# A change to a kernel

A Trainium2 kernel in raw Bass. Each change is traced through the code before it is run; then its result is given, and at the end why.

## The inputs

From the reference program:

~~~python
D_MODEL = 1024
BATCH = 1
SEQ = 512
DEPTH = 2
GRID_W = 64
N_MEM = 256
EPS = 1e-6
POOL_WIDTH = D_MODEL // 2
POOL_GROUPS = 4
POOL_GROUP_W = POOL_WIDTH // POOL_GROUPS
POOL_WINDOWS = (2, 4, 8, 16)
MLA_HEADS = 8
MLA_NOPE = 64
MLA_ROPE = 32
MLA_V = 64
MLA_QK = MLA_NOPE + MLA_ROPE
Q_LORA = D_MODEL // 4
KV_LORA = D_MODEL // 8
ROPE_THETA = 10000.0
Q_BLOCK = 128
W_IN_EVEN = POOL_WIDTH + Q_LORA + KV_LORA + MLA_ROPE
MIX_EVEN = POOL_WIDTH + MLA_HEADS * MLA_V
NA_HEADS = 16
NA_HEAD_DIM = 64
NA_KH = 8
NA_KW = 16
NA_WIDTH = NA_HEADS * NA_HEAD_DIM
MEM_HEADS = 4
MEM_HEAD_DIM = D_MODEL // MEM_HEADS
D_FF = 4 * D_MODEL
CTX_LEN = 256
N_RET_HEADS = 4
RET_HEAD_DIM = 128
N_GLA_HEADS = 4
GLA_KEY_DIM = 64
GLA_VAL_DIM = 128
GLA_GATE_RANK = 16
GLA_GATE_NORM = 16.0
D_FF_2 = 4 * D_MODEL
CHUNK = 64
ROPE_BASE = 10000.0
LN2 = 0.6931471805599453
RET_W = N_RET_HEADS * RET_HEAD_DIM
GLA_K = N_GLA_HEADS * GLA_KEY_DIM
GLA_V = N_GLA_HEADS * GLA_VAL_DIM
MIX_W = RET_W + GLA_V
def setup_inputs(seed=0):
    out = dict(first_inputs(seed))
    for name, value in second_inputs(seed + 1).items():
        if name != "x":
            out[name + "_2"] = value
    return out
def setup_inputs(seed=0):
    import zlib
    import numpy as np
    out = dict(_drawn_inputs(seed))
    spreads = {}
    factors = {'mix_norm_g': 4.163,
     'xattn_norm_g': 8.0,
     'mem_q_g': 8.0,
     'mem_tok_norm_g': 8.0,
     'mem_k_g': 8.0,
     'pool_scale': 4.696,
     'q_lora_g': 8.0,
     'kv_lora_g': 8.0,
     'mla_q_g': 8.0,
     'mla_k_g': 8.0,
     'na_q_g': 8.0,
     'na_k_g': 8.0,
     'na_rpb': 7.082,
     'ctx_2': 2.776,
     'norm1_g_2': 8.0,
     'gla_gate_b_2': 8.0,
     'gla_norm_g_2': 28.604,
     'norm2_g_2': 8.0,
     'final_g_2': 7.203}
    for name, (base, spread) in spreads.items():
        noise = np.random.default_rng([zlib.crc32(name.encode()), seed]).standard_normal(out[name].shape)
        drawn = base * np.exp(spread * noise) if base else spread * noise
        out[name] = jnp.asarray(drawn.astype(out[name].dtype))
    for name, factor in factors.items():
        out[name] = (out[name] * factor).astype(out[name].dtype)
    return out
~~~

## The kernel

This version passes the check below. Parts that the changes do not touch are left out, as marked.

~~~python
from contextlib import ExitStack
import concourse.bass as bass
import numpy as np
from concourse import mybir
F = mybir.dt.float32
R = mybir.dt.float32r
ALU = mybir.AluOpType
ACT = mybir.ActivationFunctionType
AX = mybir.AxisListType.X
EPS = 1e-6
S, C, D = 512, 256, 1024
NEG = -1.0e30
# ... lines 13 to 27 left out
COFF, CN = {}, 0
# ... lines 29 to 34 left out
    def then_inc(self, *label):
        g = self.eng
        g.n += 1
        if self.ins is not None:
            self.ins.then_inc(g.sem, 1)
        g.name(label, g.sem, g.n)
# ... lines 41 to 43 left out
    def then_inc(self, sem, *label):
        g = self.eng
        g.sent[id(sem)] = g.sent.get(id(sem), 0) + 16
        if self.ins is not None:
            self.ins.then_inc(sem, 16)
        g.name(label, sem, g.sent[id(sem)])
# ... lines 50 to 58 left out
    def wait_ge(self, *label):
        if label and self.e is None:
            return
        sem, value = self.counts[label] if label else (self.sem, self.n)
        if self.seen.get(id(sem), 0) < value:
            self.seen[id(sem)] = value
            if self.e is not None:
                self.e.wait_ge(sem, value)
    def matmul(self, o, l, r, start, stop):
        return Issued(self, self.e and self.e.matmul(o, l, r, start=start, stop=stop, skip_group_check=True))
    def transpose(self, o, i, ident):
        return Issued(self, self.e and self.e.transpose(o, i, ident))
    def activation(self, o, i, f, **kw):
        return Issued(self, self.e and self.e.activation(o, i, f, **kw))
# ... lines 73 to 75 left out
    def tensor_tensor(self, o, a, b, op):
        return Issued(self, self.e and self.e.tensor_tensor(o, a, b, op))
    def tensor_scalar(self, o, a, s1, s2, op0, op1=None):
        if op1 is None:
            return Issued(self, self.e and self.e.tensor_scalar(o, a, s1, None, op0))
        return Issued(self, self.e and self.e.tensor_scalar(o, a, s1, s2, op0, op1))
    def scalar_tensor_tensor(self, o, a, s1, b, op0, op1):
        return Issued(self, self.e and self.e.scalar_tensor_tensor(out=o, in0=a, scalar=s1, in1=b, op0=op0, op1=op1))
# ... lines 84 to 103 left out
        self.bank, self.ps, self.t0, self.n, self.opens = bank, ps, t0, n, opens
# ... lines 105 to 107 left out
        self.m, self.c0, self.views = m, c0, views
# ... lines 109 to 118 left out
def program(nc, A, out):
# ... lines 120 to 184 left out
    SQ = [place([128, S]) for _ in range(2)]
# ... lines 186 to 194 left out
    P = [ctx.enter_context(nc.psum_tensor(f"ps{i}", [128, 512], F)) for i in range(8)]
    def cst(name, rows_=128, cols=None):
        o = COFF[name]
        w = dict(CSTS)[name] if cols is None else cols
        return CST[0:rows_, o:o + w]
# ... lines 200 to 209 left out
    def feat(i, ms, segs, c0s=None):
# ... lines 211 to 226 left out
        u.segs = segs
# ... lines 228 to 231 left out
        u.segs, n = segs, len(segs)
# ... lines 233 to 290 left out
        segs = both if l == 0 else lat
# ... lines 292 to 322 left out
    ar = Area(D1)
# ... lines 324 to 329 left out
    ar = Area(D1S)
# ... lines 331 to 333 left out
    E0.PT, E0.V = [ar([128, 4, S]) for _ in range(2)], ar([128, 4, 512])
    E0.R, E0.U, E0.U2 = [ar([128, S + 32]) for _ in range(4)], ar([128, S + 32]), ar([128, S + 32])
    E0.PW, E0.RQ, E0.RQS, E0.NRQ = ar([128, 4, 128]), ar([128, 64]), ar([128, 64]), ar([128, 64])
    ar = Area(pt, pt + 16384)
    E0.CQ, E0.CKV, E0.KR, E0.KSQ, E0.SN = ar([128, 2, S]), ar([128, S]), ar([128, S]), ar([128, S]), ar([128, S])
    E0.WKV = ar([128, 1024])
    ar = Area(HRbase := DYN, D1S)
# ... lines 341 to 345 left out
    ar = Area(D1S)
    O1 = Tiles()
    O1.M = place([128, 2, 8, S], R, ar.at)
    O1.Q, O1.K, O1.V = ar([128, 8, S]), ar([128, 8, S]), ar([128, 4, D])
    O1.SB = [ar([128, 4, 256]) for _ in range(2)]
    O1.PT = [ar([128, 2, S]) for _ in range(2)]
    O1.BT = [ar([128, 272]) for _ in range(2)]
    O1.BE = [ar([128, 512]) for _ in range(2)]
    O1.MASK, O1.RCOL = ar([128, 512]), ar([128, 4])
    O1.EPQ, O1.EPR = (O1.SB[i][:, 0:2, :].rearrange("p a b -> p (a b)") for i in range(2))
    ar = Area(D1S)
    MA = Tiles()
    MA.Q, MA.M = place([128, 8, S], F, ar.at), ar([128, 2, 8, S], R)
    MA.SB = [ar([128, 4, 256]) for _ in range(2)]
    MA.PT = [ar([128, 2, S]) for _ in range(2)]
    def ff_area(T, with_ada):
        ar = Area(DYN + 2 * 8 * T * 4)
        f = Tiles()
        f.HID = [ar([128, 2, 4, T], R) for _ in range(2)]
        if with_ada:
            f.ADA = [ar([128, 2048]) for _ in range(2)]
            f.ACC = [ar([128, 2, 256]) for _ in range(2)]
            f.ACH = [ar([128, 2, 512], R) for _ in range(2)]
            f.ROW = [ar([1, 512]) for _ in range(2)]
# ... lines 370 to 373 left out
    ar = Area(D1)
    CIN = [place([128, D], F, D1 + 49152 + 4096 * i) for i in range(2)]
    T = S + C
    ar = Area(D1)
    H = Tiles()
    H.Q, H.K, gqk = ar([128, 4, T]), ar([128, 4, T]), ar.at
    H.GQ, H.GK, H.MG = ar([128, 2, T]), ar([128, 2, T]), place([128, 4, T], F, gqk)
    H.RG = [place([128, S], F, ar.at + 2048 * i) for i in range(3)]
    H.KT = ar([128, 6, 256])
    H.GV, H.DT, H.UP, H.DEC = ar([128, 6, 512]), ar([33, T]), ar([33, 512]), ar([128, 2, 12])
# ... lines 384 to 392 stand in the diff
    ar = Area(YB + 8192, YB + 16384)
    H.CT, H.GS = ar([128, XR]), [ar([128, 256]) for _ in range(2)]
    ar = Area(HRbase, D1)
    XN = ar([128, 8, S])
    OT = [ar([128, D]) for _ in range(4)]
    RT, MT = ST4[0], ST4[1]
    def ret_tasks(l):
        out_ = []
        for h in range(4):
            out_ += [(h, i, 0, S, i == 0, i == 5) for i in range(6)]
            if l == 0:
                out_ += [(h, i, S, C, i == 4, i == 5) for i in (4, 5)]
        return out_
    def last_task(l, h, z):
        return [y for y, t in enumerate(ret_tasks(l)) if t[0] == h and int(t[2] > 0) == z][-1]
    def head_end(l, h):
        return [y for y, t in enumerate(ret_tasks(l)) if t[0] == h][-1]
    def segs_of(l):
        return both if l == 0 else lat
    def ret_units(l):
        tasks, out_ = ret_tasks(l), []
        steps = ([("var", 0, 2), ("end", 0, 4), ("var", 1, 4), ("end", 1, 6), ("half", 0, 6), ("half", 1, 7)] if l == 0 else
                 [("var", 0, 2), ("end", 0, 4)])
        for h in range(4):
            if h > 0:
                out_.append(("factors", h))
# ... lines 419 to 424 stand in the diff
        return out_ if l == 0 else out_[:-2] + [("half", 2, 0)] + out_[-2:] + [("half", 3, 0)]
    def out_bank(l, h, z):
        return 2 + z if l == 0 else 2 + h % 2
    def ret_bank(l, u):
# ... lines 429 to 435 left out
    def gla_units(l):
        n, out_ = len(gla_work(l)), [("gate", 0, y) for y in range(10)]
        sums = [("sum", x) for x in range(len(gla_sums(l)) + 1)]
        for d in range(2):
            out_ += [("cum", d, j) for j in range(2)] + [("kv", d, c, j) for c in (0, 4, 8) for j in range(2)]
            for y in range(max(n, 10 if d == 0 else 0)):
                if y < n:
                    out_.append(("work", d, y))
                if d == 0 and y < 10:
                    out_.append(("gate", 1, y))
                if d == 1 and y >= 8:
                    out_.append(sums.pop(0))
        return out_ + sums
    def gla_banks(l):
        seq, work = [], gla_work(l)
        for u in gla_units(l):
            if u[0] == "gate" and u[2] < 6:
                seq.append(("gx", u[1], u[2]))
            elif u[0] == "gate" and u[2] < 9:
                seq += [("gend", u[1], i) for i in two(u[2] - 6)]
            elif u[0] in ("cum", "kv"):
                seq += [(*u, z) for z in range(2)]
            elif u[0] == "work":
# ... lines 459 to 463 left out
    def mixed_units(l):
        r, g, out_, y = ret_units(l), gla_units(l), [], 0
# ... lines 466 to 484 left out
    def tensor(pe):
        free = {b: [] for b in range(8)}
        def opening(b):
            for label in free[b]:
                pe.wait_ge(*label)
# ... lines 490 to 493 left out
        def feature(u, x, ready_k, pairs=None):
            wv = weights(u)
            ss = [v.s for v in u.tiles[0].views]
            for pair in u.pairs if pairs is None else pairs:
                for kk in range(u.kc):
                    for label in ready_k(kk, ss):
                        pe.wait_ge(*label)
                    for t in pair:
                        for (a, b) in TERMS:
                            first, last = kk == 0 and (a, b) == (0, 0), kk == u.kc - 1 and (a, b) == (1, 0)
# ... lines 504 to 513 left out
        def tokens(u, x, ready_k):
            wv = weights(u)
            for t in u.tiles:
                v = t.views[0]
                for kk in range(8):
                    for label in ready_k(kk, [int(t.m > 3)]):
                        pe.wait_ge(*label)
                    for (a, b) in TERMS:
                        first, last = kk == 0 and (a, b) == (0, 0), kk == 7 and (a, b) == (1, 0)
# ... lines 523 to 527 left out
        def square_sum(key, bank, n, ks, buf, count=8):
            for k in ks:
                if k == 0:
                    opening(bank)
                pe.wait_ge("square", key, k)
                pe.matmul(P[bank][:, 0:n], cst("ones"), buf[k % 2][:, 0:n], k == 0, k == count - 1).then_inc(
                    "sumsq", key, k)
            free[bank] = [("rs", key)]
        def last_sums(key, segs):
            for s, n in segs:
# ... lines 538 to 540 left out
                for k in (6, 7):
                    pe.wait_ge("square", (key, s), k)
                    pe.matmul(P[6 + s][:, 0:n], cst("ones"), (SQ, SQC)[s][k % 2][:, 0:n], False, k == 7).then_inc("sumsq", (key, s), k)
# ... lines 544 to 563 left out
        def head_sum(key, bank, ones_, n, rows_, bufs):
            opening(bank)
            for j, b in enumerate(bufs):
                pe.wait_ge("hsq", key, j)
                pe.matmul(P[bank][0:rows_, 0:n], ones_, SQ[b][0:rows_, 0:n], j == 0, j == len(bufs) - 1).then_inc(
                    "hss", key, j)
            free[bank] = [("rs", key)]
        def attention(key, nh, nk, scores, sc_ready, sbanks, tbanks, vw, vm, dst, sb, pt, prep):
# ... lines 572 to 585 left out
            for h in range(-1, nh + 1):
                for q in range(4):
                    if h + 1 < nh:
                        for label in sc_ready(h + 1):
                            pe.wait_ge(*label)
# ... lines 591 to 597 left out
                    if h > 0 and q < vm:
                        g, m = h - 1, q
                        bk = 4 + (g + m) % 2
                        r0, r1, _ = dst(g, m)
# ... lines 602 to 635 left out
        def last_down(u, x, ready_k):
# ... lines 637 to 644 left out
            token_sums(SQ[0], ("square", ("fin", 0), 6), False, False).then_inc("sumsq", ("fin", 0), 6)
            token_sums(SQ[1], ("square", ("fin", 0), 7), False, True).then_inc("sumsq", ("fin", 0), 7)
            for i in range(4):
                out_transposes(1, i, (6, 7))
        def feed_forward(ff, tiles, x, ready_k, key, segs, l=None):
# ... lines 650 to 917 left out
    def hybrid_tensor(pe, l, feature, tokens, square_sum, opening, free, normed, project_out, feed_forward):
        nkey, segs, tasks = f"n1_{l}", segs_of(l), ret_tasks(l)
        x = normed(nkey)
        def turn(m):
# ... lines 922 to 927 left out
            pe.matmul(P[bk][:, :], cst("perm2d"), src, True, True).then_inc("rot", l, m)
# ... lines 929 to 956 left out
        def key_scores(y):
            h, i, q0, n, first, last = tasks[y]
# ... lines 959 to 962 left out
            pe.matmul(P[bk][:, 0:n], H.K[:, h, 128 * i:128 * i + 128], H.Q[:, h, q0:q0 + n], True, True).then_inc("rsc", l, y)
            free[bk] = [("decayed", l, y)]
        def values(y):
            h, i, q0, n, first, last = tasks[y]
# ... lines 967 to 972 left out
            pe.wait_ge("decayed", l, y)
            pe.matmul(P[ob][:, 0:n], H.V[:, i, 128 * h:128 * h + 128], SQ[y % 2][:, 0:n], first, last).then_inc("rpv", l, y)
            if last:
                free[ob] = [("square", ("fin", l, h, int(q0 > 0)), 0)]
        def ret(u):
# ... lines 978 to 983 left out
            elif u[0] == "var":
# ... lines 985 to 987 left out
                pe.wait_ge("square", ("fin", l, h, z), 0)
                pe.matmul(P[bk][:, 0:n], cst("ones"), RS[z][:, 0:n], True, True).then_inc("sumsq", ("fin", l, h, z), 0)
# ... lines 990 to 994 left out
        work = gla_work(l)
        def gate(d, y):
# ... lines 997 to 1002 left out
            elif y < 9:
                for i in two(y - 6):
# ... lines 1005 to 1007 left out
                    pe.matmul(P[bk][:, 0:256], cst(("GT", "LT")[d]), H.G[:, i, :], True, True).then_inc("gend", l, d, i)
                    free[bk] = [("gend_out", l, d, i)]
        def cum(d, j):
            for i in range(6):
# ... lines 1012 to 1017 left out
                if i in (3, 5):
                    ins.then_inc("cum", l, d, j, i // 4)
# ... lines 1020 to 1051 left out
        def gla(u):
            if u[0] == "gate":
                gate(*u[1:])
            elif u[0] == "cum":
                cum(*u[1:])
            elif u[0] == "kv":
                kv(*u[1:])
            elif u[0] == "work":
                d, y = u[1:]
                i, par = work[y]
# ... lines 1062 to 1064 left out
                if y + 1 < len(work):
# ... lines 1066 to 1078 left out
                                    H.GS[y % 2][:, 128 * j:128 * j + 128], False, j == 1)
                ins.then_inc("gout", l, d, i, par)
                free[ob] = [("gsum", l, d, i, par)]
            elif u[0] == "sum" and u[1] < len(gla_sums(l)):
                x, (h, z) = u[1], gla_sums(l)[u[1]]
# ... lines 1084 to 1090 stand in the diff
            if u[0] == "product":
                use = U.out2r[l][u[1] // 4]
                feature(use, H.RH, lambda kk, ss: [("clo", l, kk, s) for s in ss], [use.pairs[u[1] % 4]])
        key_scores(0)
        for mixer, u in mixed_units(l):
            {"ret": ret, "gla": gla, "out": out_half}[mixer](u)
        project_out(U.out2[l], HR2[:, :, 4:8, :], lambda kk, ss: [("clo", l, 4 + kk, s) for s in ss], f"n2_{l}", segs)
        feed_forward(U.ff2[l], FF2, HR2, normed(f"n2_{l}"), "n1_1" if l == 0 else "fin", segs)
    def scalar(act):
# ... lines 1100 to 1114 left out
        def square(j, src, n, rows_, label, *after):
# ... lines 1116 to 1119 left out
            act.activation(SQ[j][0:rows_, 0:n], src, ACT.Square).then_inc(*label)
        def squares_of(key, bufs, src, n, ks, after):
            for k in ks:
                if bufs is SQ:
                    square(k % 2, src[:, k, :], n, 128, ("square", key, k), after(k))
                    sq_free[k % 2] = ("sumsq", key, k)
                else:
# ... lines 1127 to 1129 left out
                    act.activation(bufs[k % 2][:, 0:n], src[:, k, :], ACT.Square).then_inc("square", key, k)
        def square_of(key, s, src, n, k, after):
# ... lines 1132 to 1141 left out
            act.activation(o[:, 0:n], src[:, k, :], ACT.Square).then_inc("square", (key, s), k)
# ... lines 1143 to 1146 left out
        def roots(items, inv_n):
            for (key, ps, rows_, r, label) in items:
                if rs_free[r] is not None:
                    act.wait_ge(*rs_free[r])
                act.wait_ge(*label)
                act.activation(RS[r][0:rows_, 0:ps.shape[-1]], ps, ACT.Ln, bias=EP[0:rows_, 0:1], scale=inv_n).then_inc(
                    "ln", key)
            for (key, ps, rows_, r, label) in items:
                act.wait_ge("ln", key)
                o = RS[r][0:rows_, 0:ps.shape[-1]]
                act.activation(o, o, ACT.Exp, scale=-0.5).then_inc("guess", key)
# ... lines 1158 to 1163 left out
        def norm(key, streams, hr, hr_free, cols=None, only=(0, 1), middle={}):
            for s, (ps, n, t0, sh) in enumerate(streams):
# ... lines 1166 to 1168 left out
                for label in hr_free:
                    act.wait_ge(*label)
# ... lines 1171 to 1191 left out
        def scaled_root(key, ps, r, free):
# ... lines 1193 to 1196 left out
            act.activation(RS[r][:, :], RS[r][:, :], ACT.Exp, scale=-0.5).then_inc("guess", key)
            rs_free[r] = free
        def raise_tile(key, gain, k, after, cols=None):
            act.wait_ge(*after)
            if cols is None:
                act.activation(HR1[:, 0, k, :], X[:, k, :], ACT.Copy, scale=vec(gain, k)).then_inc("nhi", key, k, 0)
            else:
# ... lines 1204 to 1206 left out
                act.activation(v, X[:, k, :], ACT.Copy, scale=vec(gain, k)).then_inc("nv", key, k, 0)
                act.wait_ge("nv", key, k, 0)
                act.activation(blocked(HR1[:, 0, k, :]), cols(v), ACT.Copy).then_inc("nhi", key, k, 0)
        def attention(key, nh, nk, sbanks, tbanks, scale, biased, vm, dst, out_hr, sb, pt, prep):
# ... lines 1211 to 1220 left out
            for h in range(-1, nh + 1):
                for q in range(4):
                    if h + 1 < nh:
# ... lines 1224 to 1227 left out
                        if biased:
                            act.activation(o, o, ACT.Exp, bias=st[:, 1:2], scale=1.0, accum_out=st[:, 2:3]).then_inc(
                                "exp", key, g, q)
                        else:
# ... lines 1232 to 1234 left out
                            act.activation(o, ps, ACT.Exp, bias=st[:, 1:2], scale=scale, accum_out=st[:, 2:3]).then_inc(
# ... lines 1236 to 1259 left out
        def feed_forward(ff, tiles, nkey, key, segs, streams, l=None):
            f1, f2 = ff
            at_t, step = [0], [0]
            if l is not None:
                act.activation(tiles.ONES[:, :], cst("ones"), ACT.Copy).then_inc("ones_r", l)
# ... lines 1265 to 1272 left out
            def first_products():
                s = step[0] - 1
                if l is not None and s in mod_first:
# ... lines 1276 to 1279 left out
                    for c in range(2):
                        act.activation(tiles.ACC[b % 2][:, c, :], tiles.ADA[b % 2][:, 0:256], ACT.Copy, scale=SIL[:, 0, c:c + 1]).then_inc(
# ... lines 1282 to 1292 left out
            def up_late(j):
                for u in f1[j]:
# ... lines 1295 to 1301 left out
                    for x, t in enumerate(u.tiles):
                        act.wait_ge("ev", u.n, t.m, 0)
                        act.activation(TMP[x][:, :], TMP[x][:, :], ACT.Square).then_inc("sqr", key, j, t.m, 0)
# ... lines 1305 to 1308 left out
            def up(j):
                if l is not None:
                    return up_late(j)
                for u in f1[j]:
                    start(u)
                    for t in u.tiles:
                        for z, v in enumerate(t.views):
# ... lines 1316 to 1324 left out
                            act.activation(tb, tb, ACT.Square).then_inc("sqr", key, j, t.m, v.s)
# ... lines 1326 to 1368 left out
        act.activation(LG[:, 0:16], vec("decay", 0, 16), ACT.Exp).then_inc("lg_exp")
        act.wait_ge("lg_1m")
        act.activation(LG[:, 32:48], LG[:, 16:32], ACT.Ln).then_inc("lg_ln")
        def x_squares(*ks):
            for k in ks:
# ... lines 1374 to 1377 left out
                act.activation(o[:, :], X[:, k, :], ACT.Square).then_inc("square", ("mix0", 0), k)
# ... lines 1379 to 1409 left out
        act.activation(E0.KSQ[64:96, :], u.tiles[1].views[0].ps[96:128, :], ACT.Square).then_inc("krsq")
# ... lines 1411 to 1426 left out
        for x, (kind, n) in enumerate(latent):
# ... lines 1428 to 1430 left out
            act.activation(squares[x % 4][:, :], ps, ACT.Square).then_inc("psq", x)
# ... lines 1432 to 1435 left out
        act.activation(E0.RQ[:, :], P[6][:, 0:64], ACT.Ln, bias=EP[:, 0:1], scale=1.0 / 96).then_inc("ln", "mlar")
        act.wait_ge("ln", "mlar")
        act.activation(E0.RQ[:, :], E0.RQ[:, :], ACT.Exp, scale=-0.5).then_inc("guess", "mlar")
        sq_free[0] = sq_free[1] = ("psum", 11)
        rs_free[0] = ("kf", 7)
        for i in (0, 2):
            act.wait_ge("val", i)
            act.activation(E0.V[:, i, :], P[latent_banks[i]][:, :], ACT.Copy).then_inc("val_out", i)
# ... lines 1444 to 1449 left out
        for h in range(-1, 9):
            for q in range(4):
                g = h + 1
                if g < 8:
# ... lines 1454 to 1457 left out
                    act.activation(E0.SB[g % 2][:, q, :], P[(4 * g + q) % 3][:, :], ACT.Exp, bias=st[:, 1:2],
                                   scale=E0.RQS[:, 16 * q + g:16 * q + g + 1], accum_out=st[:, 2:3]).then_inc("sfree", "mla", g, q)
# ... lines 1460 to 1467 left out
                if q == 0 and 3 <= h < 7:
                    m = h - 3
                    act.wait_ge("pmix", m)
                    act.activation(E0.M[:, 0, m, :], P[6][:, :], ACT.Copy, scale=vec("pool_s", m)).then_inc("mixed_hi", m)
# ... lines 1472 to 1511 left out
        for b, u in enumerate(U.na_v):
# ... lines 1513 to 1516 left out
            for t in u.tiles:
                if t.m // 2 % 2:
                    act.wait_ge(*ready(u, t))
                    act.wait_ge("rcol")
                    act.activation(O1.V[:, t.m, 256 * b:256 * b + 256], t.views[0].ps, ACT.Copy,
                                   scale=O1.RCOL[:, t.m:t.m + 1]).then_inc("ev", u.n, t.m, 0)
        act.wait_ge(*whole(U.na_v[3]))
        for h in range(-1, 17):
            for q in range(4):
                if h + 1 < 16:
# ... lines 1527 to 1529 left out
                    act.activation(o, o, ACT.Exp, bias=st[:, 0:1], scale=-1.0, accum_out=st[:, 2:3]).then_inc("exp", "na", g, q)
# ... lines 1531 to 1555 left out
        act.activation(RT[:, :], P[6][:, 0:4], ACT.Ln, bias=EP[:, 0:1], scale=1.0 / D).then_inc("ln", "fin")
        act.wait_ge("ln", "fin")
        act.activation(RT[:, :], RT[:, :], ACT.Exp, scale=-0.5).then_inc("guess", "fin")
        act.wait_ge("rs", "fin")
        for i in range(4):
            act.wait_ge("outT", i, 1)
            act.activation(OT[i][:, 512:1024], P[(2, 5, 7, 0)[i]][:, :], ACT.Copy, scale=RT[:, i:i + 1]).then_inc("out_part", i, 1)
    def hybrid_scalar(act, l, start, square, sq_free, rs_free, roots, norm, project_out, feed_forward, early_root):
        nkey, segs, tasks = f"n1_{l}", segs_of(l), ret_tasks(l)
        hr_free = [whole(U.ff[1][1][7][1]) if l == 0 else whole(U.ff2[0][1][7][-1])]
        streams = [(P[6], S, 0, lambda k: MOD[l][:, k, 0:1]), (P[7], C, S, lambda k: MOD[l][:, k, 1:2])]
        norm(nkey, streams, HR2, hr_free, only=(0,), middle={3: lambda: start(U.rg[l][0]), 5: lambda: early_root(nkey, 1, C)})
# ... lines 1568 to 1594 left out
        for t in u.tiles:
            act.wait_ge(*ready(u, t))
            for z, v in enumerate(t.views):
                act.activation(H.GQ[:, t.m, v.t0:v.t0 + v.n], v.ps, ACT.Copy, scale=0.125).then_inc("ev", u.n, t.m, z)
# ... lines 1599 to 1601 left out
        for u in U.rq[l]:
            start(u)
            for t in u.tiles:
                act.wait_ge(*ready(u, t))
                for z, v in enumerate(t.views):
                    act.activation(H.Q[:, t.m, v.t0:v.t0 + v.n], v.ps, ACT.Copy, scale=128 ** -0.5).then_inc("ev", u.n, t.m, z)
        for u in U.rk[l]:
# ... lines 1609 to 1616 stand in the diff
            if b == 1:
                factors(0)
            for t in u.tiles:
                if t.m // 2 % 2:
                    v, st, ps = H.V[:, t.m, 256 * b:256 * b + 256], ST4[4 + t.m % 2], t.views[0].ps
# ... lines 1622 to 1625 left out
                    act.activation(st[:, 2:4], st[:, 0:2], ACT.Copy, scale=-1.0 / 128).then_inc()
                    act.wait_ge()
                    for h in range(2):
                        w = v[:, 128 * h:128 * h + 128]
                        act.activation(w, w, ACT.Identity, bias=st[:, 2 + h:3 + h]).then_inc("centred", l, b, t.m, h)
# ... lines 1631 to 1636 stand in the diff
                    act.wait_ge("rpv", l, last_task(l, h, z))
                    act.wait_ge(*(("fdone", l, h - 1, z) if h > 0 else ("turned", l, 7)))
                    act.activation(TMP[z][:, 0:n], P[out_bank(l, h, z)][:, 0:n], ACT.Copy).then_inc("fcopy", l, h, z)
                    act.activation(RS[z][:, 0:n], P[out_bank(l, h, z)][:, 0:n], ACT.Square).then_inc("square", ("fin", l, h, z), 0)
            elif u[0] == "var":
# ... lines 1642 to 1648 left out
                act.activation(H.SC[:, 0:n], RS[z][:, 0:n], ACT.Square, scale=1.0 / 16).then_inc("guess2", ("fin", l, h, z))
            elif u[0] == "half":
# ... lines 1651 to 1657 left out
        gb, work, sums = gla_banks(l), gla_work(l), gla_sums(l)
        def first_outputs(y):
            i, par = work[y]
            ov = H.O[:, :, 128 * i:128 * i + 128].rearrange("p (x q) k -> p x q k", q=2)[:, :, par, :]
            act.wait_ge("gout", l, 0, i, par)
# ... lines 1663 to 1672 stand in the diff
                act.wait_ge("gx", l, d, i)
                if i >= 2:
                    act.wait_ge("g", l, d, i - 2)
                elif d == 1:
                    act.wait_ge("ke", l, 0, 4 + i)
                act.activation(x, P[gb["gx", d, i]][:, 0:256], ACT.Abs).then_inc("g_abs", l, d, i)
                act.wait_ge("g_abs", l, d, i)
                act.activation(x, x, ACT.Exp, scale=-1.0).then_inc("g_exp", l, d, i)
                act.wait_ge("g_exp", l, d, i)
                act.activation(x, x, ACT.Ln, bias=1.0).then_inc("g_ln", l, d, i)
            elif u[0] == "gate" and u[2] < 9:
                d = u[1]
                for i in two(u[2] - 6):
                    act.wait_ge("gend", l, d, i)
                    act.wait_ge(*(("ke", l, d, i - 2) if i >= 2 else ("g", l, d, 4 + i)))
                    act.activation(H.GT[i % 2][:, 0:256], P[gb["gend", d, i]][:, 0:256], ACT.Exp, scale=1.0 / 16).then_inc(
                        "gend_out", l, d, i)
            elif u[0] == "cum":
                d, j = u[1:]
                act.wait_ge(*whole(U.rv[l][1]))
                for z, (t0, n) in enumerate(both):
                    act.wait_ge("cum", l, d, j, z)
                    if d == 1:
                        act.wait_ge("gout", l, 0, *work[-1])
                    act.activation(H.QD[:, j, t0:t0 + n], P[gb["cum", d, j, z]][:, 0:n], ACT.Exp, scale=1.0 / 16).then_inc(
                        "qd_exp", l, d, j, z)
                    act.activation(H.KI[:, j, t0:t0 + n], P[gb["cum", d, j, z]][:, 0:n], ACT.Exp, scale=-1.0 / 16).then_inc(
                        "ki_exp", l, d, j, z)
            elif u[0] == "sum":
                x = u[1]
                if x < len(sums):
# ... lines 1704 to 1714 stand in the diff
                    g = H.RG[y % 3][:, 0:n]
                    act.wait_ge(*(("gnormed", l, y - 3) if y >= 3 else ("ke", l, 1, 5)))
                    act.wait_ge("sumsq", ("gla", l), y)
                    act.activation(g, P[gb["sum", y]][:, 0:n], ACT.Ln, bias=EP[:, 0:1], scale=1.0 / 128).then_inc("ln", ("gla", l, y))
# ... lines 1719 to 1725 stand in the diff
            h, z = sums[x]
            t0, n = segs[z]
            act.wait_ge("gnormed", l, x)
            act.activation(HR2[:, 0, 4 + h, t0:t0 + n], H.MG[:, h, t0:t0 + n], ACT.Copy, scale=-1.0).then_inc("chi", l, 4 + h, z)
        for mixer, u in mixed_units(l):
            {"ret": ret, "gla": gla, "out": out_half}[mixer](u)
# ... lines 1732 to 1736 left out
        norm(f"n2_{l}", [(P[6 + s], n, (0, S)[s], lambda k, s=s: MOD[l][:, 24 + k, s:s + 1]) for s, (_, n) in enumerate(streams)],
             HR2, [whole(U.out2[l][-1])], middle={3: lambda: start(U.ff2[l][0][0][0])} | (
                 {5: lambda: early_root(f"n2_{l}", 1, C)} if l == 0 else {}))
        feed_forward(U.ff2[l], FF2, f"n2_{l}", "n1_1" if l == 0 else "fin", [n for _, n in segs], streams)
    RANGES = ((640, 1152), (256, 640), (1152, 1408), (0, 256))
# ... lines 1742 to 1747 left out
    def vector(dve):
# ... lines 1749 to 1782 left out
        def norm(key, streams, hr, lo_free=(), cols=None, only=(0, 1), between=None, middle={}):
# ... lines 1784 to 1795 left out
            for x, (k, s) in enumerate(seq):
                ps, n, t0, src, g, sh = streams[s]
                if k == 0:
# ... lines 1799 to 1803 left out
                    for label in lo_free if x == 0 else ():
                        dve.wait_ge(*label)
# ... lines 1806 to 1835 left out
        def attention(key, nh, nk, sbanks, scale, bias, vm, dst, out_hr, sb, prep, biased_by=None):
# ... lines 1837 to 1845 left out
            for h in range(-1, nh + 1):
                if h + 1 == nh:
                    divide(nh - 1, 3)
                for q in range(4):
                    if h + 1 < nh:
# ... lines 1851 to 1854 left out
                        if bias:
# ... lines 1856 to 1859 left out
                            dve.scalar_tensor_tensor(o.rearrange("p (a b) -> p a b", b=64), ps.rearrange("p (a b) -> p a b", b=64),
                                                     scale, biased_by(g, q), ALU.mult, ALU.add).then_inc("sfree", key, g, q)
# ... lines 1862 to 1866 left out
                        dve.tensor_scalar(st[:, 1:2], st[:, 0:1], -1.0 if bias else -scale, None, ALU.mult).then_inc(
# ... lines 1868 to 1878 left out
        def add_to(u, streams, after=None, gain=None, tiles=None):
# ... lines 1880 to 1899 left out
        def feed_forward(ff, tiles, key, streams, l=None, gain=None):
# ... lines 1901 to 1925 left out
            def up(j):
                for u in f1[j]:
                    start(u)
                    first = l is not None and u is f1[0][0]
# ... lines 1930 to 2075 left out
        for i in (1, 3):
            dve.wait_ge("val", i)
            dve.tensor_copy(E0.V[:, i, :], P[latent_banks[i]][:, :]).then_inc("val_out", i)
# ... lines 2079 to 2231 left out
    def hybrid_vector(dve, l, start, newton, norm, add_to, project_out, feed_forward):
        nkey, segs, tasks = f"n1_{l}", segs_of(l), ret_tasks(l)
# ... lines 2234 to 2248 left out
        def turned(m):
# ... lines 2250 to 2252 left out
            dve.tensor_tensor(v, P[6 + m % 2][:, :], H.CT[:, S:2 * S], ALU.mult).then_inc("rotv", l, m)
            dve.tensor_tensor(x, x, H.CT[:, 0:S], ALU.mult).then_inc()
# ... lines 2255 to 2278 left out
        for b, u in enumerate(U.rq[l] + U.rk[l]):
# ... lines 2280 to 2283 left out
                    dve.wait_ge(*ready(u, t))
                    for z, v in enumerate(t.views):
                        dve.tensor_copy(H.K[:, t.m, v.t0:v.t0 + v.n], v.ps).then_inc("ev", u.n, t.m, z)
            if b > 0:
# ... lines 2288 to 2300 stand in the diff
                turned(6)
                turned(7)
                dve.wait_ge("x_away", l)
            start(u)
            if b == 1:
                dve.wait_ge("ret_distance", l)
                factors(0)
            for t in u.tiles:
                if t.m // 2 % 2 == 0:
                    v, st = H.V[:, t.m, 256 * b:256 * b + 256].rearrange("p (h x) -> p h x", h=2), ST4[t.m % 2]
# ... lines 2311 to 2315 left out
                    dve.wait_ge()
                    mean = st[:, 2:4].rearrange("p (h a) -> p h a", a=1).broadcast_to([128, 2, 128])
                    dve.tensor_tensor(v, ps, mean, ALU.subtract).then_inc("ev", u.n, t.m, 0)
        def part(h, c0, n):
            for y, (a, b) in enumerate(RANGES):
# ... lines 2321 to 2335 stand in the diff
                    dve.tensor_tensor(a[:, 0:n], H.CT[:, x1:x1 + n], H.CT[:, x2:x2 + n], ALU.add).then_inc()
                    dve.wait_ge()
                    dve.wait_ge("rsc", l, y)
                    dve.tensor_tensor(a[:, 0:n], ps[:, 0:n], a[:, 0:n], ALU.mult).then_inc("decayed", l, y)
                else:
                    x0 = XOFF + q0 - 128 * i
                    part(h, x0, n)
                    dve.wait_ge("rsc", l, y)
                    dve.tensor_tensor(a[:, 0:n], ps[:, 0:n], H.CT[:, x0:x0 + n], ALU.mult).then_inc("decayed", l, y)
            elif u[0] == "end":
# ... lines 2346 to 2349 left out
                dve.wait_ge("guess2", ("fin", l, h, z))
# ... lines 2351 to 2357 left out
            elif u[0] == "half":
# ... lines 2359 to 2371 left out
        gb, work, sums = gla_banks(l), gla_work(l), gla_sums(l)
# ... lines 2373 to 2376 left out
        def gate(d, y):
            if 0 < y < 7:
                i = y - 1
                dve.wait_ge("g_ln", l, d, i)
                if d == 1:
                    dve.wait_ge("cum", l, 0, 1, 1)
                    dve.wait_ge("gend", l, 0, 5)
                dve.scalar_tensor_tensor(H.G[:, i, :], P[gb["gx", d, i]][:, 0:256], 0.0, H.GT[i % 2][:, 0:256], ALU.min,
                                         ALU.subtract).then_inc("g", l, d, i)
            if y >= 7:
                for i in two(y - 7):
# ... lines 2388 to 2390 left out
                    dve.tensor_tensor(H.KE[:, i, :], H.GT[i % 2][:, 0:256], H.KT[:, i, :], ALU.mult).then_inc("ke", l, d, i)
# ... lines 2392 to 2403 left out
        def states(d, n, j):
            order = chunk_order(d)
            if d == 1 and n == 0:
                dve.wait_ge("gout", l, 0, *work[-1])
# ... lines 2408 to 2417 left out
        def clip(d, y):
            i, par = work[y]
            a = H.GS[y % 2][:, :]
            if y >= 2:
                dve.wait_ge("gout", l, d, *work[y - 2])
            elif d == 1:
                dve.wait_ge("gout", l, 0, *work[y - 2])
# ... lines 2425 to 2431 left out
        def gather(d, y):
            i, par = work[y]
            ov = H.O[:, :, 128 * i:128 * i + 128].rearrange("p (x q) k -> p x q k", q=2)[:, :, par, :]
# ... lines 2435 to 2438 left out
            gv = H.MG[:, :, 128 * i:128 * i + 128].rearrange("p (x q) k -> p x q k", q=2)[:, :, par, :]
# ... lines 2440 to 2442 left out
        def gla(u):
            if u[0] == "gate":
                gate(*u[1:])
            elif u[0] == "cum" and u[2] == 1:
                decays(u[1], 0)
            elif u[0] == "kv":
# ... lines 2449 to 2453 left out
            elif u[0] == "work":
# ... lines 2455 to 2458 left out
                if y + 1 < len(work):
                    clip(d, y + 1)
                if y > 0 and d == 1:
                    gather(d, y - 1)
                if y + 1 == len(work) and d == 1:
                    gather(d, y)
            elif u[0] == "sum" and u[1] >= 1:
                x = u[1] - 1
# ... lines 2467 to 2473 stand in the diff
                dve.wait_ge()
                dve.scalar_tensor_tensor(v, s, -1.5, v, ALU.add, ALU.mult).then_inc("gnormed", l, x)
                if x > 0:
                    gla_low(x - 1)
        def gla_low(x):
# ... lines 2479 to 2481 left out
            dve.scalar_tensor_tensor(HR2[:, 1, 4 + h, t0:t0 + n], H.MG[:, h, t0:t0 + n], -1.0,
                                     HR2[:, 0, 4 + h, t0:t0 + n].bitcast(F), ALU.mult, ALU.subtract).then_inc("clo", l, 4 + h, z)
        for mixer, u in mixed_units(l):
            {"ret": ret, "gla": gla, "out": out_half}[mixer](u)
# ... lines 2486 to 2491 left out
    def gpsimd(pl):
        def add_squares(key, segs):
            for k, s in [(k, s) for k in (1, 2, 3) for s in range(len(segs))] + [(k, s) for s in range(len(segs)) for k in (4, 5)]:
                n = segs[s]
                if k == 1:
                    pl.wait_ge("square", (key, s), 0)
                else:
                    pl.wait_ge("added", (key, s), k - 1)
                pl.wait_ge("square", (key, s), k)
                pl.tensor_tensor(RS[s][:, 0:n], RS[s][:, 0:n], (SQ, SQC)[s][k % 2][:, 0:n], ALU.add).then_inc(
                    "added", (key, s), k)
        for k in range(1, 6):
            if k == 1:
                pl.wait_ge("square", ("mix0", 0), 0)
            else:
                pl.wait_ge("added", ("mix0", 0), k - 1)
            pl.wait_ge("square", ("mix0", 0), k)
# ... lines 2509 to 2567 left out
        for l in range(2):
# ... lines 2569 to 2582 left out
            for mixer, u in mixed_units(l):
                if mixer == "ret" and u[0] == "task" and u[1] in [head_end(l, h) for h in range(4)]:
                    h = ret_tasks(l)[u[1]][0]
                    pl.wait_ge("gates_away", l, 0)
                    pl.wait_ge("rsc", l, u[1])
                    pl.dma_start(H.K[:, h, 0:nt], away[:, 0, h, 0:nt]).then_inc(s_gback[l][h], "gate_back", l, h)
                    if h == 3:
                        pl.wait_ge("rpv", l, u[1])
# ... lines 2591 to 2599 left out
                if mixer == "gla" and u == ("work", 1, 0):
# ... lines 2601 to 2604 left out
                    pl.dma_start(H.MG[:, :, 0:nt], away[:, 1, :, 0:nt]).then_inc(s_mback[l], "gate_back", l, 4)
            if l == 0:
                pl.wait_ge("decay_log", l, 3, 3)
# ... lines 2608 to 2611 left out
    def sync(sp):
# ... lines 2613 to 2618 left out
        def row_in(l, key):
# ... lines 2620 to 2622 left out
            sp.dma_start(SQ[1][0:24, :], A["mod_rows"][l]).then_inc(s_mod, "mod_in", l)
# ... lines 2624 to 2637 left out
        sp.dma_start(CST[:, :], A["cst"]).then_inc(s_first)
# ... lines 2639 to 2692 left out
        for l in range(2):
# ... lines 2694 to 2696 left out
            sp.dma_start(H.CT[:, 0:S], A["cos2d"]).then_inc(s_ret[l])
            sp.dma_start(H.CT[:, S:2 * S], A["sin2d"]).then_inc(s_ret[l], "ret_rope", l)
# ... lines 2699 to 2701 left out
            sp.dma_start(H.DR[:, :], A["drel"]).then_inc(s_drel[l], "ret_distance", l)
# ... lines 2703 to 2711 left out
    with nc.Block() as blk:
        @blk.sync
        def _(e):
            sync(Engine(e, s_sp, counts))
        @blk.tensor
        def _(e):
            tensor(Engine(e, s_pe, counts))
        @blk.scalar
        def _(e):
            scalar(Engine(e, s_act, counts))
        @blk.vector
        def _(e):
            vector(Engine(e, s_dve, counts))
        @blk.gpsimd
        def _(e):
# ... lines 2727 to 2773 left out
    ar = (row[None, :] * fr[:, None]).astype(f4).astype(np.float64)
# ... lines 2775 to 2841 left out
~~~

## The check

Each version is built for the chip and then run in the instruction-level simulator with its race detector on. The run must end, and the outputs must be finite and agree with the reference within bounds. A version can fail by a data race, a semaphore race, a deadlock, NaN or inf, wrong values, a read of memory that it has not written, or a refusal by the build. The simulator fills memory that was never written with NaN and refuses most reads of bytes that still belong to an earlier tile.

## Change 1, to the kernel above

~~~diff
--- before.py
+++ after.py
@@ -384,9 +384,8 @@
     ar = Area(HRbase, D1)
     H.G, H.QD, H.KI = ar([128, 6, 256]), ar([128, 2, T]), ar([128, 2, T])
     H.KE, H.STT, H.O = ar([128, 6, 256]), ar([128, 2, 12, 128]), ar([128, 4, T])
-    H.GSQ = [H.G[:, 2 * i:2 * i + 2, :].rearrange("p a b -> p (a b)") for i in range(2)]
     ar = Area(XB, YB)
-    H.V, H.GT = ar([128, 6, 512]), [ar([128, S]) for _ in range(2)]
+    H.V, H.GT, H.CN = ar([128, 6, 512]), [ar([128, 256]) for _ in range(2)], ar([128, 512])
     ar = Area(YB, YB + 8192)
     H.DR, H.SC = ar([128, XR]), ar([128, S])
     H.RH = place([128, 2, 4, T], R, D1)
@@ -419,6 +418,8 @@
             for x, y in enumerate(y for y, t in enumerate(tasks) if t[0] == h):
                 out_.append(("task", y))
                 out_ += [(s, h - 1, z) for s, z, w in steps if h > 0 and w == x]
+                if h < 3 and x == 3:
+                    out_.append(("ahead", h + 1))
                 if l == 1 and h > 1 and x == 1:
                     out_.append(("half", h - 2, 0))
         out_ += [("task", len(tasks))] + [(s, 3, z) for s, z, _ in steps]
@@ -1084,7 +1085,7 @@
                 bk = gb[u]
                 opening(bk)
                 pe.wait_ge("square", ("gla", l), x)
-                pe.matmul(P[bk][:, 0:segs[z][1]], cst("ones"), H.GSQ[x % 2][:, 0:segs[z][1]], True, True).then_inc(
+                pe.matmul(P[bk][:, 0:segs[z][1]], cst("ones"), SQ[x % 2][:, 0:segs[z][1]], True, True).then_inc(
                     "sumsq", ("gla", l), x)
                 free[bk] = [("mean", ("gla", l, x))]
         def out_half(u):
@@ -1609,8 +1610,13 @@
             start(u)
         def factors(h):
             for y, (c0, c1) in enumerate(RANGES):
-                act.wait_ge("decay_log", l, h, y)
-                act.activation(H.CT[:, c0:c1], H.CT[:, c0:c1], ACT.Exp).then_inc("decay", l, h, y)
+                if y == 0 and h > 0:
+                    act.wait_ge("decayed", l, head_end(l, h - 1))
+                    act.wait_ge("ahead", l, h)
+                    act.activation(H.CT[:, c0:c1], H.CN[:, :], ACT.Copy).then_inc("decay", l, h, 0)
+                else:
+                    act.wait_ge("decay_log", l, h, y)
+                    act.activation(H.CT[:, c0:c1], H.CT[:, c0:c1], ACT.Exp).then_inc("decay", l, h, y)
         act.wait_ge("x_away", l)
         for b, u in enumerate(U.rv[l]):
             start(u)
@@ -1631,6 +1637,9 @@
         def ret(u):
             if u[0] == "factors":
                 factors(u[1])
+            elif u[0] == "ahead":
+                act.wait_ge("ahead_log", l, u[1])
+                act.activation(H.CN[:, :], H.CN[:, :], ACT.Exp).then_inc("ahead", l, u[1])
             elif u[0] == "task" and u[1] - 1 in [head_end(l, h) for h in range(4)]:
                 h = tasks[u[1] - 1][0]
                 for z, (t0, n) in enumerate(segs):
@@ -1663,10 +1672,8 @@
             act.activation(ov, P[gb["gout", 0, y]][:, 0:256].rearrange("p (h k) -> p h k", h=2), ACT.Copy).then_inc(
                 "gsum", l, 0, i, par)
         def gla(u):
-            if u[0] == "work" and u[1] == 0 and u[2] > 0:
-                first_outputs(u[2] - 1)
-            if u == (("cum", 1, 0) if len(work) > 10 else ("gate", 1, len(work) - 1)):
-                first_outputs(len(work) - 1)
+            if u[0] == "work" and u[1] == 0:
+                first_outputs(u[2])
             if u[0] == "gate" and u[2] < 6:
                 d, i = u[1:]
                 x = H.GT[i % 2][:, 0:256]
@@ -1704,11 +1711,10 @@
                     h, z = sums[x]
                     t0, n = segs[z]
                     act.wait_ge("gsum", l, 1, *work[min(len(work), (8, 12)[z]) - 1])
-                    act.wait_ge("gend", l, 1, 5)
-                    act.wait_ge("cum", l, 1, 1, 1)
+                    act.wait_ge("rpv", l, len(tasks) - 1)
                     if x >= 2:
                         act.wait_ge("gnormed", l, x - 2)
-                    act.activation(H.GSQ[x % 2][:, 0:n], H.O[:, h, t0:t0 + n], ACT.Square).then_inc("square", ("gla", l), x)
+                    act.activation(SQ[x % 2][:, 0:n], H.O[:, h, t0:t0 + n], ACT.Square).then_inc("square", ("gla", l), x)
                 if 0 < x <= len(sums):
                     y = x - 1
                     n = segs[sums[y][1]][1]
@@ -1719,7 +1725,7 @@
                     act.wait_ge("ln", ("gla", l, y))
                     act.activation(g, g, ACT.Exp, scale=-0.5).then_inc("guess", ("gla", l, y))
                     act.wait_ge("guess", ("gla", l, y))
-                    act.activation(H.GSQ[y % 2][:, 0:n], g, ACT.Square, scale=1.0 / 16).then_inc("guess2", ("gla", l, y))
+                    act.activation(SQ[y % 2][:, 0:n], g, ACT.Square, scale=1.0 / 16).then_inc("guess2", ("gla", l, y))
                 if x >= 2:
                     gla_high(x - 2)
         def gla_high(x):
@@ -2288,13 +2294,15 @@
                 turned(2 * b - 2)
                 turned(2 * b - 1)
         def factors(h):
+            for y, (c0, c1) in enumerate(RANGES):
+                if y > 0 or h == 0:
+                    dve.wait_ge()
+                    decay_log(h, H.CT[:, c0:c1], H.DR[:, c0:c1], "decay_log", l, h, y)
+        def decay_log(h, v, r, *label):
             lf, lb = LG[:, 8 * l + h:8 * l + h + 1], LG[:, 8 * l + 4 + h:8 * l + 5 + h]
-            for y, (c0, c1) in enumerate(RANGES):
-                v, r = H.CT[:, c0:c1], H.DR[:, c0:c1]
-                dve.wait_ge()
-                dve.tensor_scalar(v, r, lb, None, ALU.mult).then_inc()
-                dve.wait_ge()
-                dve.scalar_tensor_tensor(v, r, lf, v, ALU.mult, ALU.min).then_inc("decay_log", l, h, y)
+            dve.tensor_scalar(v, r, lb, None, ALU.mult).then_inc()
+            dve.wait_ge()
+            dve.scalar_tensor_tensor(v, r, lf, v, ALU.mult, ALU.min).then_inc(*label)
         for b, u in enumerate(U.rv[l]):
             if b == 0:
                 start(u)
@@ -2321,15 +2329,25 @@
                 if a < c0 + n and c0 < b:
                     dve.wait_ge("decay", l, h, y)
         def ret(u):
-            if u[0] == "factors":
-                factors(u[1])
+            if u[0] == "ahead":
+                h = u[1]
+                c0, c1 = RANGES[0]
+                dve.wait_ge()
+                if h > 1:
+                    dve.wait_ge("decay", l, h - 1, 0)
+                decay_log(h, H.CN[:, :], H.DR[:, c0:c1], "ahead_log", l, h)
             elif u[0] == "task" and u[1] < len(tasks):
                 y = u[1]
                 h, i, q0, n, first, last = tasks[y]
                 a, ps = SQ[y % 2], P[ret_bank(l, ("score", y))]
                 if y >= 2:
                     dve.wait_ge("rpv", l, y - 2)
-                if q0 == 0 and i >= 4:
+                if first and q0 == 0 and h > 0:
+                    dve.wait_ge("ahead", l, h)
+                    dve.wait_ge("rsc", l, y)
+                    dve.tensor_tensor(a[:, 0:n], ps[:, 0:n], H.CN[:, 0:n], ALU.mult).then_inc("decayed", l, y)
+                    factors(h)
+                elif q0 == 0 and i >= 4:
                     x1, x2 = XOFF + 256 - 128 * (i - 4), XOFF - 512 - 128 * (i - 4)
                     part(h, x1, n)
                     part(h, x2, n)
@@ -2467,7 +2485,7 @@
                 h, z = sums[x]
                 t0, n = segs[z]
                 dve.wait_ge("gmul", l, *work[min(len(work), (8, 12)[z]) - 1])
-                v, r, s = H.MG[:, h, t0:t0 + n], H.RG[x % 3][:, 0:n], H.GSQ[x % 2][:, 0:n]
+                v, r, s = H.MG[:, h, t0:t0 + n], H.RG[x % 3][:, 0:n], SQ[x % 2][:, 0:n]
                 dve.wait_ge("guess2", ("gla", l, x))
                 dve.scalar_tensor_tensor(s, P[gb["sum", x]][:, 0:n], 128 * EPS, s, ALU.add, ALU.mult).then_inc("mean", ("gla", l, x))
                 dve.scalar_tensor_tensor(v, v, vec(f"gla_g{l}"), r, ALU.mult, ALU.mult).then_inc()
~~~

### Trace

1. The diff, hunk by hunk.
 - Layout: `H.GSQ` (views of `H.G`) is deleted. `H.GT` shrinks from two [128, 512] to two [128, 256], and `H.CN` [128, 512] is added in `Area(XB, YB)`.
 - `ret_units`: a unit `("ahead", h + 1)` is added after task x == 3 of heads 0 to 2.
 - PE gla sum: the moving operand becomes `SQ[x % 2]`.
 - ACT `factors`: for h > 0, range 0 of `H.CT` is copied from `H.CN`.
 - ACT `ret`: an "ahead" branch runs Exp on `H.CN`.
 - ACT `gla`: `first_outputs(y)` moves into work unit y.
 - ACT sum: squares and `guess2` go to `SQ`. The waits on `gend` and `cum` are replaced by `rpv` of the last task.
 - DVE `factors`: split out as `decay_log`; range 0 is skipped for h > 0.
 - DVE `ret`: an "ahead" branch is added. The first task of a head multiplies by `H.CN`, then calls `factors(h)`.
 - DVE sum: `s` becomes `SQ[x % 2]`.

2. Space. Old `H.V` is 6*512*4 = 12288 bytes and the two `GT` 2*2048 = 4096, total 16384. New is 12288 + 2*1024 + 2048 = 16384. The area does not grow. Every printed use of `H.GT` is `[:, 0:256]`, or `x = H.GT[i % 2][:, 0:256]`, so the halved tile covers them.

3. Does `H.CN` hold the right columns? It is computed from `H.DR[:, 640:1152]`, 512 wide. The first task has i = 0, q0 = 0, n = 512, so it would read from `x0 = XOFF`. `XOFF` is not printed, but the ranges fix it: i = 3 needs XOFF - 384 and `x2 = XOFF - 512 - 128 * (i - 4)` at i = 5 needs XOFF - 640, which starts at 0 if XOFF is 640. At i = 4, `x1` is 896 and ends at 1408, the last column of the ranges. So `H.CN[:, 0:n]` equals `H.CT[:, 640:1152]`. The values agree.

4. Who writes `H.CN` first, and over what? Its bytes lie in the old X area. DVE does `dve.wait_ge("x_away", l)` before the value tiles, and ACT does `act.wait_ge("x_away", l)`. The first CN write, `ahead` of head 1, comes in the mixed loop after both. X has left by then.

5. CN round by round. At `ahead` 1, DVE writes CN with `tensor_scalar`, self-waits, then runs `scalar_tensor_tensor` labelled `ahead_log`. ACT waits for that, runs Exp and labels it `ahead`. At the first task of head 1, DVE waits `("ahead", l, 1)` and reads. ACT copies CN to CT after the same wait. At `ahead` 2, DVE first does `dve.wait_ge()`, which covers its own read, and `dve.wait_ge("decay", l, 1, 0)`, which covers the ACT copy. `ahead` 3 does the same with head 2. Same-engine read-after-write needs a wait on DVE, and `decay_log` has one between its two instructions. Each reuse is closed.

6. Reuse of CT. ACT overwrites range 0 after `("decayed", l, head_end(l, h - 1))`, the last DVE read for the old head. DVE overwrites ranges 1 to 3 in `factors(h)`, each after `dve.wait_ge()`, and DVE alone reads them. ACT then takes Exp after `decay_log`. The second task, x0 = 512, touches ranges 0 and 1, and `part` waits `decay` for both. The pool's `("decay_log", l, 3, 3)` is still emitted, last of the DR reads, since `ahead` 3 precedes it on DVE.
 Head 0: DVE's condition `y > 0 or h == 0` emits all four, and ACT's else branch takes all four. The labels match.

7. Is there a cycle around `factors(h)`? ACT sits at unit `("factors", h)` until DVE issues `decay_log` 1 to 3, which now come after the first task of the head, one ret unit later. DVE needs `ahead` (an earlier ACT unit), `rpv` y - 2, and `rsc` y. `key_scores(0)` before the loop shows that scores run one ahead. DVE's first task does not need ACT's copy, because it reads CN. So ret units alone give no cycle.
 If a gla unit lies between, DVE must pass it without ACT. DVE `gate(y)` takes `g_ln` of i = y - 1, an earlier ACT unit. `clip` waits on PE's `gout`, whose bank in the first pass can need `gsum` from earlier ACT work units. The body of `mixed_units` is left out, and so is that of `decays`, so a cum unit in that gap cannot be checked. No printed line makes the cycle.

8. `("ahead", h)` itself: DVE waits `decay` of head h - 1, emitted by ACT at an earlier unit, and ACT waits `ahead_log` of the same unit. No cycle. On PE the unit meets no printed branch, but lines 990 to 994 are left out.

9. `first_outputs(y)` at work y. ACT waits `("gout", l, 0, i, par)`, which PE emits in the same unit. PE's work needs `clip(d, y)`, issued by DVE at unit y - 1, and its visible parts need nothing from ACT later than the unit. The old final call at ("cum", 1, 0) or at a gate is replaced by work unit n - 1, which precedes both. All of 0 to 11 (or 0 to 7) are emitted once. Bank readers finish earlier than before, and `gsum` still marks them.

10. SQ in the gla sums. ACT writes `SQ[x % 2]` after `("rpv", l, len(tasks) - 1)`. PE values for both SQ buffers are then done, since the Trainium skill's tensor engine page says that matmuls complete in program order. At x >= 2 the wait is `gnormed` x - 2, issued by DVE after the read of `s`. PE reads after `square`; ACT overwrites with `guess2` after `ln`, which follows `sumsq`. DVE waits `guess2`, writes `s`, self-waits, reads `s`. Each access is ordered. `H.G` is no longer touched, so dropping `gend` and `cum` loses nothing.

11. Could the `rpv` wait hang? PE would have to reach a sum unit before `values` of the last task. For l == 0, 10 + 30 + 8 + 9 = 57 gla units precede the first sum, out of 69. For l == 1, every sum is after both work passes. For l == 0, ret has about 63 units. Whether ret ends first depends on the omitted lines of `mixed_units`; the out products, which read `H.RH` through `clo`, suggest that ret ends early to leave products for the tail. No printed line puts a sum ahead of the last task.

12. The next users of SQ are the squares of `n2`. They follow DVE's residual add, which follows PE's `out2` products, which wait `clo` of 4 + kk. `clo` follows `gnormed` on DVE, so the last SQ reads are behind it. The omitted `sq_free` values are not needed for this order.

13. Operands: ACT Copy from SBUF to SBUF, a DVE multiply with one PSUM input and one SBUF input, an fp32 matmul moving operand of 512 or 256 columns. All are legal by the Trainium skill's PSUM page, which allows one tensor input from PSUM.

14. Weighing. Buffers and labels close. The remaining risk is a deadlock from the unit order, at `factors(h)` (step 7) or at the `rpv` wait (step 11), and both hang on omitted lines. The riskiest new access is the rewrite of `H.CN` at `ahead` h, closed by `dve.wait_ge("decay", l, h - 1, 0)`. The forecast is a pass.

Verdict before the run: it passes the check (chance of passing: 73 in 100).

### Result

The version passed the check.

## Why change 1 passed

A near version failed with a data race:

~~~text
RaceCondition: Single-core race (core 0)
READ(t126_174) without proper synchronization with prior op WRITE(t126_174) which is Activation instruction #1870, but this READ is only synchronized with Activation instructions through #1869.
Prior Instruction I-21718 : ACT Activation wait:S[dve_done]>=3047 out=[dt.float32@t126_174_set:[[512, 128], [1, 512]]] in=[dt.float32@t126_174_set:[[512, 128], [1, 512]], 0, 1, 0] func=ActivationFunctionType.Exp  update:S[act_done]++1
[cut]
~~~

From that version to this one:

~~~diff
--- before.py
+++ after.py
@@ -1613,4 +1613,5 @@
                 if y == 0 and h > 0:
                     act.wait_ge("decayed", l, head_end(l, h - 1))
+                    act.wait_ge("ahead", l, h)
                     act.activation(H.CT[:, c0:c1], H.CN[:, :], ACT.Copy).then_inc("decay", l, h, 0)
                 else:
~~~

The easiest place to break is the new same-engine handoff through `H.CN`. In the "ahead" unit ACT runs `act.activation(H.CN[:, :], H.CN[:, :], ACT.Exp)` and marks it `("ahead", l, u[1])`. Later `factors(h)` has ACT read the same tile: `act.activation(H.CT[:, c0:c1], H.CN[:, :], ACT.Copy)`. Just before it stands `act.wait_ge("ahead", l, h)`.

The near version lacks only that wait. Its `act.wait_ge("decayed", l, head_end(l, h - 1))` orders DVE's old reads of `H.CT`. It does not prove that the Exp has landed. The message names the earlier write as ACT Activation #1870, an in-place Exp on a [128, 512] tile after a DVE wait. It says that the READ is synchronized with Activation instructions only through #1869. The shape and function fit `H.CN`; the reader is not printed, but the one changed line makes the Copy the likely reader.

The deciding rule comes from the message: the checker asks for a wait or an explicit drain even between two ACT instructions, when the later one reads what the earlier one wrote. The Trainium skill's VectorE page points the same way: it reports a ScalarE accumulator output read stale as the next instruction's `scale` when no semaphore stands between.

The other reader is safe through `dve.wait_ge("ahead", l, h)`, and the next overwrite through `dve.wait_ge("decay", l, h - 1, 0)`.

On a chip. No chip run of this version is shown, and a pass in the simulator leaves that open.

The trace in hindsight. The forecast was right. Step 5 decided it: "ACT copies CN to CT after the same wait" names the guarding wait. It stated a same-engine rule only for DVE, and step 14 ranked the later rewrite as riskiest, so the ACT write-then-read was not singled out.

Step 6 is false in "DVE alone reads them" for ranges 1 to 3: ACT's in-place Exp reads them too. The old head's Exp is ordered before DVE's overwrite because `part` waits for "decay".

Steps 7, 8, 11 and 14 left doubts resting on omitted lines of `mixed_units`, `decays` and PE's `ret`. The pass settles that neither `factors(h)` nor the `rpv` wait deadlocks in the checked build. The counts 57, 69 and 63 recount correctly.

To carry over. When a change stages a value in a new tile that one engine writes and the same engine later reads, find a wait or an explicit drain that proves that write complete, such as a wait on its own label; a wait on another engine's earlier work may not cover it.
